# A change to a kernel

A Trainium2 kernel in Tile. Each change is traced through the code before it is run; then its result is given, and at the end why.

## The inputs

From the reference program:

~~~python
D_MODEL = 1024
BATCH = 1
SEQ = 512
DEPTH = 2
CTX_LEN = 256
GRID_W = 64
FOURIER_WIDTH = D_MODEL // 4
N_FOURIER_HEADS = 4
FOURIER_HEAD_DIM = FOURIER_WIDTH // N_FOURIER_HEADS
V_HEAD_DIM = 64
QK_NOPE_DIM = 64
QK_ROPE_DIM = 32
QK_HEAD_DIM = QK_NOPE_DIM + QK_ROPE_DIM
N_MLA_HEADS = (D_MODEL - FOURIER_WIDTH) // V_HEAD_DIM
MLA_WIDTH = N_MLA_HEADS * V_HEAD_DIM
Q_LORA_RANK = 384
KV_LORA_RANK = 128
MIX_WIDTH = FOURIER_WIDTH + MLA_WIDTH
IN_PROJ_WIDTH = FOURIER_WIDTH + Q_LORA_RANK + KV_LORA_RANK + QK_ROPE_DIM
D_FF = 2816
CONV_WIDTH = 3
ROPE_THETA = 10000.0
NORM_EPS = 1e-6
Q_BLOCK = 128
SOFTMAX_SCALE = QK_HEAD_DIM ** -0.5
N_MOD = 6
kernel_name = "hybrid_fourier_mla_convffn_dit"
_drawn_inputs = setup_inputs
def setup_inputs(seed: int = 0) -> dict:
    key = jax.random.key(seed)
    ks = jax.random.split(key, 24)
    f32 = jnp.float32
    def nrm(k, shape, scale):
        return jax.random.normal(k, shape, f32) * scale
    def gain(k, shape):
        return 1.0 + 0.02 * jax.random.normal(k, shape, f32)
    L, D = DEPTH, D_MODEL
    return {
        "x": jax.random.normal(ks[0], (BATCH, SEQ, D), f32),
        "c": jax.random.normal(ks[1], (BATCH, D), f32),
        "ctx": jax.random.normal(ks[2], (BATCH, CTX_LEN, D), f32),
        "c_ctx": jax.random.normal(ks[3], (D,), f32),
        "w_ada": nrm(ks[4], (L, D, N_MOD * D), 0.5 * D ** -0.5),
        "b_ada": nrm(ks[5], (L, N_MOD * D), 0.02),
        "g_mix": gain(ks[6], (L, D)),
        "w_in": nrm(ks[7], (L, D, IN_PROJ_WIDTH), D ** -0.5),
        "w_fourier": nrm(ks[8], (L, FOURIER_WIDTH, FOURIER_WIDTH), FOURIER_WIDTH ** -0.5),
        "b_fourier": nrm(ks[9], (L, FOURIER_WIDTH), 0.02),
        "g_q_a": gain(ks[10], (L, Q_LORA_RANK)),
        "w_q_b": nrm(ks[11], (L, Q_LORA_RANK, N_MLA_HEADS * QK_HEAD_DIM), Q_LORA_RANK ** -0.5),
        "g_kv_a": gain(ks[12], (L, KV_LORA_RANK)),
        "w_kv_b": nrm(ks[13], (L, KV_LORA_RANK, N_MLA_HEADS * (QK_NOPE_DIM + V_HEAD_DIM)), KV_LORA_RANK ** -0.5),
        "w_out": nrm(ks[14], (L, MIX_WIDTH, D), MIX_WIDTH ** -0.5),
        "g_ffn": gain(ks[15], (L, D)),
        "w_up": nrm(ks[16], (L, D, 2 * D_FF), D ** -0.5),
        "w_dw": nrm(ks[17], (L, CONV_WIDTH, 2 * D_FF), CONV_WIDTH ** -0.5),
        "b_dw": nrm(ks[18], (L, 2 * D_FF), 0.02),
        "w_down": nrm(ks[19], (L, D_FF, D), D_FF ** -0.5),
        "g_final": gain(ks[20], (D,)),
    }
def setup_inputs(seed=0):
    import zlib
    import numpy as np
    out = dict(_drawn_inputs(seed))
    spreads = {}
    factors = {'ctx': 4.223,
     'g_mix': 8.0,
     'b_fourier': 8.0,
     'g_q_a': 8.0,
     'g_kv_a': 8.0,
     'g_ffn': 6.201,
     'b_dw': 6.966,
     'g_final': 2.95}
    for name, (base, spread) in spreads.items():
        noise = np.random.default_rng([zlib.crc32(name.encode()), seed]).standard_normal(out[name].shape)
        drawn = base * np.exp(spread * noise) if base else spread * noise
        out[name] = __import__('jax').numpy.asarray(drawn.astype(out[name].dtype))
    for name, factor in factors.items():
        out[name] = (out[name] * factor).astype(out[name].dtype)
    return out
~~~

## The kernel

This version passes the check below. Parts that the changes do not touch are left out, as marked.

~~~python
from contextlib import ExitStack
import numpy as np
import concourse.bass as bass
from concourse import mybir
from concourse.masks import make_identity
F32 = mybir.dt.float32
F32R = mybir.dt.float32r
AF = mybir.ActivationFunctionType
ALU = mybir.AluOpType
AX = mybir.AxisListType
DRAM = bass.MemoryType.DRAM
PSUM = bass.MemoryType.PSUM
P = 128
D = 1024
KD = D // P
NL, NC, NT = 512, 256, 768
DEPTH = 2
GRID_W = 64
FW = 256
HD = 64
ROPE = 32
QK = 96
NH = 12
NPAIR = NH // 2
QR = 384
D_FF = 2816
NFF = D_FF // P
EPS = 1e-6
SM_SCALE = float(QK ** -0.5)
THETA = 10000.0
LAT = (0, NL)
CTX = (NL, NT)
FULL = (0, NT)
V_BADA, V_GMIX, V_GFFN, V_GQ, V_GKV, V_BF = 0, 48, 56, 64, 67, 68
NVEC = 70
V_DW, V_BDW, NDW = 0, 132, 176
NF = 258
NFC = 130
def f(ap):
    return ap.bitcast(F32)
def bc(ap, n):
    return ap.unsqueeze(len(ap.shape)).to_broadcast(list(ap.shape) + [n])
class Emit:
    def __init__(self, ctx, tc, A):
        self.tc, self.nc, self.A = tc, tc.nc, A
        nc = self.nc
        e = ctx.enter_context
        self.cp = e(tc.tile_pool(name="cp", bufs=1))
        self.sb = e(tc.tile_pool(name="sb", bufs=1))
        self.ps = e(tc.tile_pool(name="ps", bufs=1, space=PSUM))
        self.dr = e(tc.tile_pool(name="dr", bufs=1, space=DRAM))
        self.uid = 0
    NB = 2
    def nm(self, s):
        self.uid += 1
        return f"{s}_{self.uid}"
    SLOTS = {"H": 16, "x": 8, "q": 8, "k": 8, "v": 6, "p": 9, "qs": 2, "wr": 3, "wh": 4, "wl": 4}
    def t(self, tag, dt=F32, shape=None):
        return self.sb.tile(shape or [P, NT], dt, name=self.nm(tag), tag=tag, bufs=self.SLOTS[tag])
    def big(self):
        return self.ps.tile([P, 1024], F32, name=self.nm("big"), tag="big", bufs=2)
    def sm(self):
        return self.ps.tile([P, 512], F32, name=self.nm("sm"), tag="sm", bufs=4)
    def weight(self, src, nk, m=P, heng="act", leng="dve", tags=("wh", "wl")):
        nc = self.nc
        raw = self.t("wr", F32, [P, nk, m])
        nc.sync.dma_start(out=raw, in_=src)
        step = max(1, 512 // m)
        parts = []
        for i, k0 in enumerate(range(0, nk, step)):
            k1 = min(nk, k0 + step)
            wh = self.t(tags[0], F32R, [P, k1 - k0, m])
            wl = self.t(tags[1], F32R, [P, k1 - k0, m])
            pick = lambda e: e if isinstance(e, str) else e[i % len(e)]
            self.split(wh, wl, raw[:, k0:k1, :], pick(heng), pick(leng))
            parts.append((wh, wl))
        return [(parts[k // step][0][:, k % step, :], parts[k // step][1][:, k % step, :]) for k in range(nk)]
    def split(self, h, l, x, heng="act", leng="dve"):
        nc = self.nc
        if heng == "act":
            nc.scalar.copy(out=h, in_=x)
        elif heng == "dve":
            nc.vector.tensor_copy(out=h, in_=x)
        else:
            nc.gpsimd.tensor_scalar(out=h, in0=x, scalar1=1.0, scalar2=1.0, op0=ALU.mult, op1=ALU.mult)
        eng = nc.vector if leng == "dve" else nc.gpsimd
        eng.tensor_tensor(out=l, in0=x, in1=f(h), op=ALU.subtract)
    def mm3(self, out, w, x, start, stop):
        mm = self.nc.tensor.matmul
        (wh, wl), (xh, xl) = w, x
        mm(out, wh, xh, start=start, stop=False)
        mm(out, wh, xl, start=False, stop=False)
        mm(out, wl, xh, start=False, stop=stop)
    def consts(self):
        nc, A = self.nc, self.A
        cp = self.cp
        self.cc = cp.tile([P, KD, 2], F32, name="cc")
        nc.sync.dma_start(out=self.cc, in_=A["c2"])
        self.sc = cp.tile([P, KD, 32], F32, name="sc")
        nc.vector.memset(self.sc, 0.0)
        nc.scalar.activation(out=self.sc[:, :, 0:2], in_=self.cc, func=AF.Silu)
        self.vec = []
        self.mod = []
        self.A1 = []
        self.A2 = []
        self.gq = []
        for l in range(DEPTH):
            self.vec.append(cp.tile([P, NVEC], F32, name=f"vec{l}"))
            self.mod.append(cp.tile([P, 48, 2], F32, name=f"mod{l}"))
            self.A1.append(cp.tile([P, KD, 2], F32, name=f"a1_{l}"))
            self.A2.append(cp.tile([P, KD, 2], F32, name=f"a2_{l}"))
            self.gq.append(cp.tile([P, 3], F32, name=f"gq{l}"))
        nc.sync.dma_start(out=self.vec[0], in_=A["vec"][0])
        self.ident = cp.tile([P, P], F32, name="ident")
        make_identity(nc, self.ident)
        self.ones = cp.tile([P, P], F32, name="ones")
        nc.vector.memset(self.ones, 1.0)
    def late_consts(self):
        nc, A, cp = self.nc, self.A, self.cp
        self.rope = cp.tile([P, 2, NL], F32, name="rope")
        self.tc.keep_in_program_order(nc.sync.dma_start(out=self.rope, in_=A["rope"]))
        nc.sync.dma_start(out=self.vec[1], in_=A["vec"][1])
        self.gfin = cp.tile([P, KD], F32, name="gfin")
        nc.sync.dma_start(out=self.gfin, in_=A["g_final"])
        for l in range(DEPTH):
            nc.vector.tensor_scalar(out=self.gq[l], in0=self.vec[l][:, V_GQ:V_GQ + 3], scalar1=SM_SCALE, scalar2=None, op0=ALU.mult)
    def ada(self, l, ch, tags):
        nc = self.nc
        ws = []
        for k in range(KD):
            w = self.t(tags[k % (len(tags) - 1)], F32, [P, 512])
            nc.sync.dma_start(out=w, in_=self.A["w_ada"][l, ch, k])
            ws.append(w)
        def run():
            acc = self.sm()
            for k in range(KD):
                g = k % 4
                nc.tensor.matmul(acc[32 * g:32 * g + 32, :], self.sc[:, k, :], ws[k], start=k < 4, stop=k >= 4)
            r = self.t(tags[-1], F32, [P, 512])
            nc.scalar.copy(out=r, in_=acc)
            return lambda: fin(r)
        def fin(r):
            tp = self.sm()
            for q in range(4):
                nc.tensor.transpose(out=tp[:, q * P:(q + 1) * P], in_=r[:, q * P:(q + 1) * P], identity=self.ident)
            c0 = 4 * ch
            m = self.mod[l][:, c0:c0 + 4, :]
            view = tp.rearrange("p (q j s) -> p q s j", q=4, j=4)[:, :, 0:2, :]
            nc.vector.tensor_reduce(out=m, in_=view, axis=AX.X, op=ALU.add)
# ... lines 150 to 154 left out
            else:
                return
            nc.vector.scalar_tensor_tensor(out=a[:, o:o + w, :], in0=m[:, :w, :], scalar=1.0, in1=bc(self.vec[l][:, v + o:v + o + w], 2), op0=ALU.add, op1=ALU.mult)
        return run
    def ada_rows(self):
        nc, A = self.nc, self.A
        cut = NT
        tiles = [(0, c) for c in range(40, 48)] + [(1, c) for c in range(48)]
        groups = [tiles[i:i + 3] for i in range(0, len(tiles), 3)]
        hold = {}
        def start():
            c0, c1, rest = (self.t("p") for _ in range(3))
            for s, c in enumerate((c0, c1)):
                nc.sync.dma_start(out=c, in_=A["c_row"][s:s + 1, :cut].to_broadcast([P, cut]))
                nc.sync.dma_start(out=rest[:, 256 * s:256 * s + 256], in_=A["c_row"][s:s + 1, cut:].to_broadcast([P, D - cut]))
            for c in (c0, c1, rest[:, :512]):
                nc.scalar.activation(out=c[:, :], in_=c[:, :], func=AF.Silu)
            hold["c"] = [(c0, rest[:, 0:256]), (c1, rest[:, 256:512])]
        def load(gi):
            n = len(groups[gi])
            ws = [self.t("p") for _ in range(n)]
            tail = self.t("p", F32, [P, 3, D - cut])
            nc.sync.dma_start(out=tail[:, :n, :], in_=A["w_ada_t"][gi, :, :n, cut:])
            for j in range(n):
                nc.sync.dma_start(out=ws[j], in_=A["w_ada_t"][gi, :, j, :cut])
            hold["w"] = [(ws[j], tail[:, j, :]) for j in range(n)]
        def dots(gi):
            n = len(groups[gi])
            part = self.sb.tile([P, 2, 3, 2], F32, name=self.nm("part"), tag="part", bufs=2)
            ws = hold.pop("w")
            junk = self.t("p")
            for j in range(n):
                l, c = groups[gi][j]
                for s in range(1 if l == 1 and c >= 16 else 2):
                    for q in range(2):
                        w = ws[j][q]
                        dot = nc.vector.scalar_tensor_tensor(out=junk[:, :w.shape[-1]], in0=w, scalar=1.0, in1=hold["c"][s][q], op0=ALU.mult, op1=ALU.mult, accum_out=part[:, q, j, s:s + 1])
                        self.tc.keep_in_program_order(dot)
            i = 0
            while i < n:
                l, c = groups[gi][i]
                both = not (l == 1 and c >= 16)
                m = len([g for g in groups[gi][i:] if g[0] == l and (not (l == 1 and g[1] >= 16)) == both])
                e = 2 if both else 1
                mod = self.mod[l][:, c:c + m, :e]
                nc.vector.tensor_tensor(out=mod, in0=part[:, 0, i:i + m, :e], in1=part[:, 1, i:i + m, :e], op=ALU.add)
                nc.vector.tensor_tensor(out=mod, in0=mod, in1=bc(self.vec[l][:, V_BADA + c:V_BADA + c + m], e), op=ALU.add)
                i += m
        def job(i):
            if i == 0:
                start()
            if i > 0:
                dots(i - 1)
            if i < len(groups):
                load(i)
            else:
                for a, c, v, e in ((self.A1[1], 8, V_GMIX, 2), (self.A2[1], 32, V_GFFN, 1)):
                    nc.vector.scalar_tensor_tensor(out=a[:, :, :e], in0=self.mod[1][:, c:c + KD, :e], scalar=1.0, in1=bc(self.vec[1][:, v:v + KD], e), op0=ALU.add, op1=ALU.mult)
        return [lambda i=i: job(i) for i in range(len(groups) + 1)]
    def stat_begin(self, cnt):
        return {"acc": None, "n": 0, "cnt": cnt}
    def sq_add(self, st, xk):
        nc = self.nc
# ... lines 218 to 223 left out
            nc.vector.scalar_tensor_tensor(out=sq, in0=st["acc"], scalar=eps, in1=sq, op0=ALU.add, op1=ALU.add)
            st["acc"] = sq
        else:
            nc.vector.tensor_tensor(out=st["acc"], in0=st["acc"], in1=sq, op=ALU.add)
        st["n"] += 1
    def stat_end(self, st):
        nc = self.nc
        acc, cnt = st["acc"], st["cnt"]
        n = acc.shape[-1]
        if st["n"] == 1:
            nc.vector.tensor_scalar(out=acc, in0=acc, scalar1=EPS * cnt / P, scalar2=None, op0=ALU.add)
        s = self.sm()[:, :n]
        nc.tensor.matmul(s, self.ones, acc, start=True, stop=True)
        y = self.t("p")[:, :n]
        u = self.t("p")[:, :n]
        nc.scalar.activation(out=y, in_=s, func=AF.Ln, scale=1.0 / cnt)
        nc.scalar.activation(out=y, in_=y, func=AF.Exp, scale=-0.5)
        nc.scalar.activation(out=u, in_=y, func=AF.Square)
        nc.vector.scalar_tensor_tensor(out=u, in0=s, scalar=-0.5 / cnt, in1=u, op0=ALU.mult, op1=ALU.mult)
        nc.vector.scalar_tensor_tensor(out=y, in0=u, scalar=1.5, in1=y, op0=ALU.add, op1=ALU.mult)
        return y
    def norm_apply(self, x, rstd, seg, a, b, s, H, keep=False):
        nc = self.nc
        lo, hi = seg
        n = hi - lo
        for k in range(KD):
            v = self.t("qs")[:, :n]
            nc.vector.scalar_tensor_tensor(out=v, in0=x[k][:, lo:hi], scalar=a[:, k, s:s + 1], in1=rstd, op0=ALU.mult, op1=ALU.mult)
            h, l = H[k]
            nc.scalar.activation(out=h[:, lo:hi], in_=v, func=AF.Identity, bias=b[:, k, s:s + 1])
            nc.vector.scalar_tensor_tensor(out=l[:, lo:hi], in0=v, scalar=b[:, k, s:s + 1], in1=f(h)[:, lo:hi], op0=ALU.add, op1=ALU.subtract)
            if keep:
                nc.gpsimd.tensor_scalar(out=x[k][:, lo:hi], in0=v, scalar1=1.0, scalar2=b[:, k, s:s + 1], op0=ALU.mult, op1=ALU.add)
    def affine(self, x, k0, k1, s, seg, H):
        nc = self.nc
        lo, hi = seg
        for k in range(k0, k1):
            h, l = H[k]
            c = 4 * (k // 2) + 2 + k % 2
            a, b = self.A1[0][:, k, s:s + 1], self.mod[0][:, c, s:s + 1]
            xk = x[k][:, lo:hi]
            nc.scalar.activation(out=h[:, lo:hi], in_=xk, func=AF.Identity, scale=a, bias=b)
            eng = nc.vector if k % 2 == 0 else nc.gpsimd
            eng.tensor_scalar(out=xk, in0=xk, scalar1=a, scalar2=b, op0=ALU.mult, op1=ALU.add)
            nc.vector.tensor_tensor(out=l[:, lo:hi], in0=xk, in1=f(h)[:, lo:hi], op=ALU.subtract)
    def norm_x(self, x, seg):
        lo, hi = seg
        st = self.stat_begin(D)
        for k in range(KD):
            self.sq_add(st, x[k][:, lo:hi])
        return self.stat_end(st)
    def hl(self, tag):
        return self.t(tag, F32R), self.t(tag, F32R)
    def xs(self, p, lo, hi):
        return p[0][:, lo:hi], p[1][:, lo:hi]
    def group(self, names, l):
        accs = {}
        for n in names:
            segs = [LAT] if l == 1 and n[0] in "qf" else [LAT, CTX]
            if n not in ("q1", "f0") or len(names) == 2:
                b = self.big()
                accs[n] = [(b[:, lo:hi], lo, hi) for lo, hi in segs], [(b[:, :segs[-1][1]], 0, segs[-1][1])]
            else:
                pc = [(self.sm()[:, :hi - lo], lo, hi) for lo, hi in segs]
                accs[n] = pc, pc
        return accs
    def feed(self, accs, ws, H, ks, segs=(LAT, CTX)):
        for k in ks:
            for n in accs:
                for acc, lo, hi in accs[n][0]:
                    if (lo, hi) in segs:
                        self.mm3(acc, ws[n][k], self.xs(H[k], lo, hi), k == 0, k == KD - 1)
# ... lines 296 to 345 left out
        for lo, hi in segs:
# ... lines 347 to 356 left out
    def rot(self, raw):
        nc = self.nc
        sh = self.t("p")
        nc.vector.stream_shuffle(out=sh[:, :NL], in_=raw[:, :NL], mask=[(i + 16) % 32 for i in range(32)])
        nc.vector.tensor_tensor(out=sh[:, :NL], in0=sh[:, :NL], in1=self.rope[:, 1, :], op=ALU.mult)
        nc.gpsimd.tensor_tensor(out=raw[:, :NL], in0=raw[:, :NL], in1=self.rope[:, 0, :], op=ALU.mult)
        nc.vector.tensor_tensor(out=raw[:, :NL], in0=raw[:, :NL], in1=sh[:, :NL], op=ALU.add)
    def dft_c(self):
        raw, h, l = self.t("qs", F32, [P, 256]), self.t("v", F32R, [P, 256]), self.t("v", F32R, [P, 256])
        self.nc.sync.dma_start(out=raw, in_=self.A["dft_c"])
        self.split(h, l, raw)
        return h, l
    def dft_tabs(self, s, th, tl):
        src = self.A["dft_x"] if s else self.A["dft_l"]
        n, half = src.shape[0], src.shape[-1]
        tabs = []
        for i in range(n):
            raw = self.t("qs", F32, [P, 2, half])
            self.nc.sync.dma_start(out=raw, in_=src[i])
            h, l = self.t(th, F32R, [P, 2, half]), self.t(tl, F32R, [P, 2, half])
            self.split(h, l, raw)
            tabs.append((h, l))
        return tabs
    def fourier(self, l, o, segs, mix):
# ... lines 381 to 384 left out
        for lo, hi in segs:
# ... lines 386 to 389 left out
            AB = []
# ... lines 391 to 423 left out
    def attention(self, l, o, segs, mix, fillers):
# ... lines 425 to 427 left out
        K = {}
# ... lines 429 to 434 left out
        Q = {}
        def fresh(c):
            K[c], Q[c] = self.hl("k"), self.hl("q")
            r = slice(64, 128) if c % 2 == 0 else slice(0, 64)
            for dst, src in zip(K[c], krs):
                nc.gpsimd.tensor_scalar(out=dst[r, :], in0=f(src)[r, :], scalar1=1.0, scalar2=1.0, op0=ALU.mult, op1=ALU.mult)
            if c:
                r = slice(rope_at[c] ^ 32, (rope_at[c] ^ 32) + 32)
                o = rope_at[c]
                zero = self.ident[r, o:o + 32].unsqueeze(1).to_broadcast([32, nq // 32, 32])
                for dst in Q[c]:
                    nc.gpsimd.tensor_scalar(out=dst[r, :nq].rearrange("p (a b) -> p a b", b=32), in0=zero, scalar1=1.0, scalar2=1.0, op0=ALU.mult, op1=ALU.mult)
        def heads(w, xin, dst, cuts):
            for lo, hi in cuts:
                acc = self.sm()[:, :hi - lo]
                for k in range(len(xin)):
                    self.mm3(acc, w[k], self.xs(xin[k], lo, hi), k == 0, k == len(xin) - 1)
                for j in range(2):
                    h, lw = dst[j]
                    r = slice(64 * j, 64 * j + 64)
                    nc.scalar.copy(out=h[r, lo:hi], in_=acc[r])
                    nc.vector.tensor_tensor(out=lw[r, lo:hi], in0=acc[r], in1=f(h)[r, lo:hi], op=ALU.subtract)
# ... lines 457 to 476 left out
        def scores(p, qt):
            q0 = qt * P
            Pn = []
            k0, nk = (0, NT) if q0 < NL else (NL, NC)
            for j in range(2):
                c = 2 * (p % 2) + j
                r = rows[c]
                (kh, kl), (qh, ql) = K[c], Q[c]
                if nk == NT:
                    b = self.big()
                    ranges = ((0, 512), (512, 768))
                else:
                    b = self.sm()
                    ranges = ((0, 256),)
                for lo, hi in ranges:
                    self.mm3(b[:, lo:hi], (qh[r, q0:q0 + P], ql[r, q0:q0 + P]), (kh[r, k0 + lo:k0 + hi], kl[r, k0 + lo:k0 + hi]), True, True)
                st = self.sb.tile([P, 4], F32, name=self.nm("st"), tag="st", bufs=6)
                nc.vector.tensor_reduce(out=st[:, 0:1], in_=b[:, :nk], axis=AX.X, op=ALU.max, negate=True)
                e = self.t("p")
                nc.scalar.activation(out=e[:, :nk], in_=b[:, :nk], func=AF.Exp, bias=st[:, 0:1], accum_out=st[:, 1:2])
                nc.vector.reciprocal(out=st[:, 2:3], in_=st[:, 1:2])
                nc.gpsimd.tensor_scalar(out=e[:, :nk], in0=e[:, :nk], scalar1=st[:, 2:3], scalar2=1.0, op0=ALU.mult, op1=ALU.mult)
                Pn.append(e)
            return p, qt, Pn, k0 // P, nk // P
        PT = {}
        def av(u):
# ... lines 503 to 507 left out
            for j in range(2):
                for g, i0 in enumerate(range(0, nt, 3)):
                    n = min(nt, i0 + 3) - i0
                    tp = self.sm()[:, :n * P].rearrange("p (i q) -> p i q", q=P)
                    for i in range(n):
                        nc.tensor.transpose(out=tp[:, i, :], in_=Pn[j][:, (i0 + i) * P:(i0 + i + 1) * P], identity=self.ident)
                    eng = nc.scalar.copy if g == 0 else nc.vector.tensor_copy
                    eng(out=PT[j][g][:, :n, c:c + P], in_=tp)
            if c == 0:
                return
            acc = self.sm()[:, :2 * P]
            for i in range(nt):
                for j in range(2):
                    hd = (2 * p + j) * HD
                    nc.tensor.matmul(acc[64 * j:64 * j + 64], V[t0 + i][:, hd:hd + HD], PT[j][i // 3][:, i % 3, :], start=i == 0, stop=i == nt - 1)
            h, lw = mix[2 + p]
            q = slice((qt - 1) * P, (qt + 1) * P)
            nc.scalar.copy(out=h[:, q], in_=acc)
            nc.vector.tensor_tensor(out=lw[:, q], in0=acc, in1=f(h)[:, q], op=ALU.subtract)
        project(0)
        ahead = [scores(0, qt) for qt in range(1)]
        self.fourier(l, o, segs, mix)
        wv = [self.weight(A["w_v"][l, i], 1, 384)[0] for i in range(2)]
        V = []
        for tt in range(NT // P):
            v = self.t("v")
            for i in range(2):
                acc = self.sm()[:, :384]
                self.mm3(acc, self.xs(ckv, tt * P, tt * P + P), wv[i], True, True)
                (nc.scalar.copy if i == 0 else nc.vector.tensor_copy)(out=v[:, i * 384:i * 384 + 384], in_=acc)
            V.append(v)
        pend = []
        nqt = nq // P
        for p in range(NPAIR):
            mix[2 + p] = self.hl("H")
            for qt in range(nqt):
                u = ahead.pop(0) if ahead else scores(p, qt)
                if qt == 1 and p + 1 < NPAIR:
                    project(p + 1)
                if len(pend) >= 2:
                    av(pend.pop(0))
                pend.append(u)
                if fillers:
                    fillers.pop(0)()
        while pend:
            av(pend.pop(0))
    def load_x(self, segs, srcs):
        x = [self.t("x") for _ in range(KD)]
        for k in range(KD):
            for (lo, hi), src in zip(segs, srcs):
                self.nc.sync.dma_start(out=x[k][:, lo:hi], in_=src[:, k, :])
        return x
    def ln_exp(self):
        self.tc.keep_in_program_order(self.nc.scalar.preload_act_table_set("natural_log_exp_and_others"))
    def strm(self, lo):
        return 0 if lo < NL else 1
    def project_x(self, load, nk, src, gate, x, segs, done, tick=lambda m: None, stagger=False):
        nc = self.nc
        st = [self.stat_begin(D) for _ in segs] if done else None
        nb = self.NB
        order = [(m, (0, 1)) for m in range(nb)]
        order += [(m, (0,)) for m in range(nb, 8)] + [(m, (1,)) for m in range(7, nb - 1, -1)]
        if not done:
            order = [(m, tuple(range(len(segs)))) for m in range(KD)]
        ws = {}
        late = []
        def flush():
            while late:
                s, xm = late.pop(0)
                self.sq_add(st[s], xm)
                if st[s]["n"] == KD:
                    done(s, self.stat_end(st[s]))
        if stagger:
            order = order[2:]
            accs = {}
            for m in range(2):
                ws[m] = load(m, ("wh", "wl"))
                for s, (lo, hi) in enumerate(segs):
                    acc = accs[m, s] = self.sm()[:, :hi - lo]
                    for k in range(nk - 1):
                        self.mm3(acc, ws[m][k], self.xs(src(k), lo, hi), k == 0, False)
            for m in range(2):
                for s, (lo, hi) in enumerate(segs):
                    self.mm3(accs[m, s], ws[m][nk - 1], self.xs(src(nk - 1), lo, hi), False, True)
                    xm = x[m][:, lo:hi]
                    c = self.strm(lo)
                    nc.vector.scalar_tensor_tensor(out=xm, in0=accs[m, s], scalar=gate[:, m, c:c + 1], in1=xm, op0=ALU.mult, op1=ALU.add)
                tick(m)
        for m, ss in order:
            if m not in ws:
                ws = {**{a: b for a, b in ws.items() if a == m - 1}, m: load(m, ("v", "v") if done and m < 6 and ss == (1,) and m % 2 else ("wh", "wl"))}
            wide = self.big() if m == 0 and done else None
            for s in ss:
                lo, hi = segs[s]
                acc = wide[:, lo:hi] if wide is not None else self.sm()[:, :hi - lo]
                for k in range(nk):
                    self.mm3(acc, ws[m][k], self.xs(src(k), lo, hi), k == 0, k == nk - 1)
                xm = x[m][:, lo:hi]
                c = self.strm(lo)
                nc.vector.scalar_tensor_tensor(out=xm, in0=acc, scalar=gate[:, m, c:c + 1], in1=xm, op0=ALU.mult, op1=ALU.add)
                if done:
                    flush()
                    late.append((s, xm))
            tick(m)
        flush()
    def w_out(self, l, mix, x, segs, done):
        load = lambda m, tags: self.weight(self.A["w_out"][l, m], KD, leng=("dve", "pool"), tags=tags)
        self.project_x(load, KD, lambda k: mix[k], self.mod[l][:, 16:24, :], x, segs, done)
    def pre_up(self, l):
        return {i: [self.weight(self.A["w_up"][l, i, gv], KD, heng="pool", leng="pool", tags=("q", "k")) for gv in range(2)] for i in range(1 if l == 0 else 2)}
    def ffn_first(self, l, x, H, fillers, pre, done, xs_dr):
        nc, A = self.nc, self.A
        vec = self.sb.tile([P, NDW], F32, name=self.nm("dw"), tag="dw", bufs=1)
        nc.sync.dma_start(out=vec, in_=A["dw"][l])
        gt = self.mod[l][:, 40:48, :]
        segs = (LAT, CTX)
        HF = NT // 2
        G, dram = {}, {}
        resident = range(16, NFF)
        def dw(gv, i, t):
            ft = gv * NFF + i
            return vec[:, V_DW + t * 44 + ft:V_DW + t * 44 + ft + 1]
        def bdw(gv, i):
            ft = gv * NFF + i
            return vec[:, V_BDW + ft:V_BDW + ft + 1]
        def gated(i, ys):
            nc.vector.tensor_tensor(out=ys[1], in0=ys[0], in1=ys[1], op=ALU.mult)
            if i in resident:
                G[i] = (self.t("q", F32R), self.t("k", F32R))
                self.split(*G[i], ys[1])
            else:
                dram[i] = self.dr.tile([P, NT], F32, name=self.nm("g"))
                nc.sync.dma_start(out=dram[i], in_=ys[1])
        def up(i):
            ws = pre.get(i) or [self.weight(A["w_up"][l, i, gv], KD) for gv in range(2)]
            bs = []
            for gv in range(2):
                if i % 2 == 0:
                    b = self.big()
                    bs.append([b[:, lo:hi] for lo, hi in segs])
                else:
                    bs.append([self.sm()[:, :hi - lo] for lo, hi in segs])
            for s, sg in enumerate(segs):
                for k in range(KD):
                    for gv in range(2):
                        self.mm3(bs[gv][s], ws[gv][k], self.xs(H[k], *sg), k == 0, k == KD - 1)
            ys = []
            for gv in range(2):
# ... lines 656 to 665 left out
        H = [H[k] for k in range(KD)]
        half = lambda t, c: [(h[:, c * HF:c * HF + HF], lw[:, c * HF:c * HF + HF]) for h, lw in t]
        B = {"11": half(H[:4], 0), "21": half(H[4:], 0), "22": half(H[4:], 1), "T1": half(H[:4], 1), "T2": [], "T3": [], "T4": []}
        first = []
        def combos():
            for j in range(4):
# ... lines 672 to 678 left out
                nc.vector.tensor_tensor(out=t4, in0=t2, in1=b21, op=ALU.add)
                first.append(t1)
                for n, src, tag, leng in (("T2", t2, "x", "dve"), ("T3", t3, "x", "pool"), ("T4", t4, "qk"[j % 2], "dve")):
                    o = self.t(tag, F32R, [P, 2, HF])
                    self.split(o[:, 0, :], o[:, 1, :], src, leng=leng)
                    B[n].append((o[:, 0, :], o[:, 1, :]))
        def combos_last():
            for (h, lw), src in zip(B["T1"], first):
                self.split(h, lw, src)
        def sums(i):
            gate, val = (self.t("wr", F32, [P, 2, 4 * P]) for _ in range(2))
            for gv, raw in enumerate((gate, val)):
                nc.sync.dma_start(out=raw, in_=A["w_up"][l, i, gv].rearrange("p (a k) m -> p a (k m)", a=2))
            a11, a12, a21, a22 = gate[:, 0, :], gate[:, 1, :], val[:, 0, :], val[:, 1, :]
            add = lambda o, a, b: nc.gpsimd.tensor_tensor(out=o, in0=a, in1=b, op=ALU.add)
            s1, s2 = (self.t("qs", F32, [P, 4 * P]) for _ in range(2))
            W = {}
            def sp(n, src, leng):
                wh, wl = self.t("wh", F32R, [P, 4 * P]), self.t("wl", F32R, [P, 4 * P])
                self.split(wh, wl, src, leng=leng)
                W[n] = [(wh[:, j * P:j * P + P], wl[:, j * P:j * P + P]) for j in range(4)]
            add(s1, a21, a22)
            sp("11", a11, "dve")
            add(s2, s1, a11)
            sp("s2", s2, "pool")
            sp("12", a12, "dve")
            add(a21, a21, a11)
            sp("s3", a21, "pool")
            add(a12, a12, s2)
            sp("s1", s1, "pool")
            sp("22", a22, "pool")
            sp("s4", a12, "pool")
            return W
        def up7(i):
            W = sums(i)
            us = [self.t("v") for _ in range(2)]
            u11, u12, u21, u22 = (us[g][:, c * HF:c * HF + HF] for g in range(2) for c in range(2))
            v, wide = nc.vector, []
            def prod(a, b):
                if a in ("s1", "22"):
                    if not wide:
                        t = self.big()
                        wide.extend((t[:, 512:512 + HF], t[:, :HF]))
                    acc = wide.pop()
                else:
                    acc = self.sm()[:, :HF]
                for j in range(4):
                    self.mm3(acc, W[a][j], B[b][j], j == 0, j == 3)
                return acc
            nc.scalar.copy(out=u11, in_=prod("11", "11"))
            v.tensor_tensor(out=u12, in0=prod("s2", "T2"), in1=u11, op=ALU.add)
            v.tensor_tensor(out=u11, in0=prod("12", "21"), in1=u11, op=ALU.add)
            v.tensor_tensor(out=u21, in0=prod("s3", "T3"), in1=u12, op=ALU.add)
            p5 = prod("s1", "T1")
            v.scalar_tensor_tensor(out=u22, in0=p5, scalar=-1.0, in1=u21, op0=ALU.mult, op1=ALU.subtract)
            v.tensor_tensor(out=u12, in0=p5, in1=u12, op=ALU.add)
            v.tensor_tensor(out=u21, in0=prod("22", "T4"), in1=u21, op=ALU.subtract)
            v.tensor_tensor(out=u12, in0=prod("s4", "22"), in1=u12, op=ALU.add)
            ys = []
            for gv in range(2):
                u, y = us[gv], self.t("v")
                nc.scalar.activation(out=y[:, 1:NT], in_=u[:, 0:NT - 1], func=AF.Identity, bias=bdw(gv, i), scale=dw(gv, i, 0))
                nc.scalar.copy(out=y[:, 0:NL + 1:NL], in_=bdw(gv, i).to_broadcast([P, 2]))
                v.scalar_tensor_tensor(out=y, in0=u, scalar=dw(gv, i, 1), in1=y, op0=ALU.mult, op1=ALU.add)
                v.memset(u[:, NL:NL + 1], 0.0)
                v.scalar_tensor_tensor(out=y[:, 0:NT - 1], in0=u[:, 1:NT], scalar=dw(gv, i, 2), in1=y[:, 0:NT - 1], op0=ALU.mult, op1=ALU.add)
                if gv == 0:
                    nc.scalar.activation(out=y, in_=y, func=AF.Silu)
                ys.append(y)
            gated(i, ys)
        def down(g0, g1, last, stagger=False):
            load = lambda m, tags: self.weight(A["w_down"][l, m, :, g0:g1, :], g1 - g0, leng=("dve", "pool") if last else "pool", tags=tags)
            self.project_x(load, g1 - g0, lambda k: G[g0 + k], gt, x, segs, done if last else None, lambda m: tick(m % 8 < 7 and not last), stagger)
        def tick(due):
            if due and fillers:
                fillers.pop(0)()
        up(0)
        combos()
        up(1)
        combos_last()
        for i in range(2, NFF):
            up7(i)
            tick(i in (4, 6, 8, 10, 12, 14, 16, 18, 20))
        x[:] = [self.t("x") for _ in range(KD)]
        for k in range(KD):
            nc.sync.dma_start(out=x[k], in_=xs_dr[:, k, :])
        def fetch(ids, th, tl):
            for i in ids:
                raw = self.t("v")
                nc.sync.dma_start(out=raw, in_=dram[i])
                G[i] = (self.t(th, F32R), self.t(tl, F32R))
                self.split(*G[i], raw, leng="pool")
        fetch(range(0, 8), "H", "H")
        down(16, NFF, False, True)
        fetch(range(8, 16), "q", "k")
        down(0, 8, False)
        while fillers:
            fillers.pop(0)()
        self.ln_exp()
        down(8, 16, True)
    def ffn(self, l, x, H, segs, fillers, pre, done):
        nc = self.nc
        vec = self.sb.tile([P, NDW], F32, name=self.nm("dw"), tag="dw", bufs=1)
        nc.sync.dma_start(out=vec, in_=self.A["dw"][l])
        gt = self.mod[l][:, 40:48, :]
        streams = [LAT, CTX] if segs[-1][1] == NT else [LAT]
        nt = segs[-1][1]
        G = {}
        groups = [(0, 7), (7, 14), (14, 22)]
        def up(i, pre):
            ys, bs = [], []
            ws = pre or [self.weight(self.A["w_up"][l, i, gv], KD) for gv in range(2)]
            for gv in range(2):
                if i % 2 == 0:
                    b = self.big()
                    bs.append({s: b[:, s[0]:s[1]] for s in streams})
                else:
                    bs.append({s: self.sm()[:, :s[1] - s[0]] for s in streams})
            loops = [(gv, k) for k in range(KD) for gv in range(2)] if i == 0 else [(gv, k) for gv in range(2) for k in range(KD)]
            def mms(gv, k, sg):
                s = streams[self.strm(sg[0])]
                self.mm3(bs[gv][s][:, sg[0] - s[0]:sg[1] - s[0]], ws[gv][k], self.xs(H[k], *sg), k == 0, k == KD - 1)
            if pre:
                for sg in segs:
# ... lines 803 to 809 left out
            for gv in range(2):
                ft = gv * NFF + i
                y = self.t("v")
                dw = lambda t: vec[:, V_DW + t * 44 + ft:V_DW + t * 44 + ft + 1]
                for s in streams:
                    s0, s1 = s
# ... lines 816 to 828 left out
        def down(g0, g1, last):
            load = lambda m, tags: self.weight(self.A["w_down"][l, m, :, g0:g1, :], g1 - g0, leng=("dve", "pool") if last else "dve", tags=tags)
            self.project_x(load, g1 - g0, lambda k: G[g0 + k], gt, x, segs if last or len(streams) == 2 else [LAT], done if last else None, lambda m: tick(m in (2, 5)))
        def tick(due):
            if due and fillers:
                fillers.pop(0)()
        nxt = 0
        for gi, (g0, g1) in enumerate(groups):
            lastg = gi == len(groups) - 1
            while nxt < min(NFF, g1 + (0 if lastg else 1)):
                up(nxt, pre.get(nxt))
                nxt += 1
                tick(nxt % 4)
            if lastg:
                while fillers:
                    fillers.pop(0)()
                self.ln_exp()
                down(g0, g1, True)
                return
            down(g0, g1, False)
    def program(self):
        nc, A = self.nc, self.A
        self.consts()
        x = [self.t("x") for _ in range(KD)]
        idx = {"kv": 0, "q0": 1, "q1": 2, "q2": 3}
        def begin(s, seg, src):
            lo, hi = seg
            for k in range(KD):
                nc.sync.dma_start(out=x[k][:, lo:hi], in_=src[:, k, :])
            rstd = self.norm_x(x, seg)
            for k in range(KD):
                eng = nc.gpsimd if k % 4 == 3 else nc.vector
                eng.tensor_tensor(out=x[k][:, lo:hi], in0=x[k][:, lo:hi], in1=rstd, op=ALU.mult)
        self.ln_exp()
        begin(0, LAT, A["xT"])
        H = [self.hl("H") for _ in range(KD)]
        first = ("kv", "q0")
        runs = [self.ada(0, 0, "qkv")]
        pre = {n: self.weight(A["w_in"][0, idx[n]], KD, leng="pool") for n in first}
        runs.append(self.ada(0, 1, "qkv"))
        begun = self.group(first, 0)
        for i in range(2):
            ks = range(2 * i, 2 * i + 2)
# ... lines 872 to 888 left out
        self.late_consts()
        spill = None
        for l in range(DEPTH):
            first = l == 0
            segs = [LAT, CTX] if first else [LAT]
            fl = self.ada_jobs(0, range(4, 8), "qkq") if first else []
            o = self.w_in(l, H, pre, fl, begun if first else {})
            while fl:
                fl.pop(0)()
            mix = {m: self.hl("H") for m in range(2)}
            fl = self.ada_jobs(0, range(8, 10), "HH") if first else []
            self.attention(l, o, segs, mix, fl)
            x = self.load_x(segs, [A["xT"], A["ctxT"]] if first else [spill])
            fsegs = segs if first else [(0, 256), (256, 512)]
            pre = self.pre_up(l)
            xs_dr = self.dr.tile([P, KD, NT], F32, name="xs_dr") if first else None
            def normed(s, rstd):
                if first:
                    lo, hi = fsegs[s]
                    for k in range(KD):
                        nc.sync.dma_start(out=xs_dr[:, k, lo:hi], in_=x[k][:, lo:hi])
                self.norm_apply(x, rstd, fsegs[s], self.A2[l], self.mod[l][:, 24:32, :], s if first else 0, mix, first)
            self.w_out(l, mix, x, fsegs, normed)
            nxt = {}
            def next_layer(s, rstd):
                if s == 0:
                    nxt["H"] = [self.hl("H") for _ in range(KD)]
                self.norm_apply(x, rstd, fsegs[s], self.A1[1], self.mod[1][:, 0:8, :], s, nxt["H"])
                if s == 0:
                    nxt["spill"] = self.dr.tile([P, KD, NL], F32, name="spill")
                    for k in range(KD):
                        nc.sync.dma_start(out=nxt["spill"][:, k, :], in_=x[k][:, :NL])
            def final(s, rstd):
                lo, hi = fsegs[s]
                for k in range(0, KD, 2):
                    y = self.t("p")[:, :2 * (hi - lo)].rearrange("p (j n) -> p j n", j=2)
                    for j in range(2):
                        nc.vector.scalar_tensor_tensor(out=y[:, j, :], in0=x[k + j][:, lo:hi], scalar=self.gfin[:, k + j:k + j + 1], in1=rstd, op0=ALU.mult, op1=ALU.mult)
                    nc.sync.dma_start(out=A["out"][:, k:k + 2, lo:hi], in_=y)
            fl = self.ada_rows() if first else []
            if first:
                self.ffn_first(l, x, mix, fl, pre, next_layer, xs_dr)
            else:
                self.ffn(l, x, mix, fsegs, fl, pre, final)
            if first:
                H, pre, spill = nxt["H"], {}, nxt["spill"]
    def ada_jobs(self, l, chunks, tags):
        hold = {}
        def job(c):
            fin = hold.pop("fin", None)
            if fin:
                fin()
            run = hold.pop("run", None)
            if run:
                hold["fin"] = run()
            if c is not None:
                hold["run"] = self.ada(l, c, tags)
        return [lambda c=c: job(c) for c in list(chunks) + [None, None]]
def dft_tables(n):
    half = n // 2 + 2
    i = np.arange(n)[:, None] * np.arange(half)[None, :]
    ang = 2.0 * np.pi * (i % n) / n
    sc = 1.0 / np.sqrt(n)
    t = np.stack([np.cos(ang) * sc, np.sin(ang) * sc], axis=1)
    t[:, :, n // 2 + 1:] = 0.0
    return t.astype(np.float32).reshape(n // P, P, 2, half)
def shape_constants():
    k = np.arange(HD)
    ang = 2.0 * np.pi * ((k[:, None] * k[None, :]) % HD) / HD
    c = np.zeros((P, 256), np.float64)
    for g in range(2):
# ... lines 960 to 966 left out
    q = np.tile(np.arange(GRID_W, dtype=np.float32), rows)
    a = np.concatenate([r[:, None] * inv, q[:, None] * inv], axis=-1).astype(np.float32)
    cos, sin = np.cos(a.astype(np.float64)).T, np.sin(a.astype(np.float64)).T
    rope = np.stack([np.concatenate([cos, cos]), np.concatenate([-sin, sin])], axis=1)
    rope = np.tile(rope, (4, 1, 1)).astype(np.float32)
# ... lines 972 to 977 left out
def mtiles(w, k):
    n = w.shape[-1] // P
    return w.reshape(DEPTH, k, P, n, P).transpose(0, 3, 2, 1, 4)
def feat(v):
    return v.reshape(-1, P).T
def layout(i):
# ... lines 984 to 993 left out
    a["w_ada_t"] = cols.reshape(D, -1, 3, P).transpose(1, 3, 2, 0)
    a["c_row"] = np.concatenate([i["c"], i["c_ctx"][None]], axis=0)
    order = [perm + list(range(2 * KD, 48)), list(range(48))]
    a["vec"] = np.stack([np.concatenate([
        feat(i["b_ada"][l])[:, order[l]], feat(i["g_mix"][l]), feat(i["g_ffn"][l]), feat(i["g_q_a"][l]),
        feat(i["g_kv_a"][l]), feat(i["b_fourier"][l])], axis=1) for l in range(DEPTH)])
    a["dw"] = np.stack([np.concatenate([feat(i["w_dw"][l]), feat(i["b_dw"][l])], axis=1) for l in range(DEPTH)])
# ... lines 1001 to 1003 left out
    q = i["w_q_b"].reshape(DEPTH, QR, NH, QK)
    order = [4 * g + h for g in range(NH // 4) for h in (3, 1, 0, 2)]
    q = np.concatenate([q[..., :64].reshape(DEPTH, QR, 768), q[:, :, order, 64:].reshape(DEPTH, QR, 384)], axis=-1)
    a["w_q"] = mtiles(q, 3)
    kv = i["w_kv_b"].reshape(DEPTH, P, NH, 128)
    a["w_k"] = kv[..., :64].reshape(DEPTH, P, NPAIR, P).transpose(0, 2, 1, 3)
    a["w_v"] = kv[..., 64:].reshape(DEPTH, P, 2, 384).transpose(0, 2, 1, 3)
    a["w_four"] = mtiles(i["w_fourier"], 2)
    a["w_out"] = mtiles(i["w_out"], KD)
    a["w_up"] = mtiles(i["w_up"], KD).reshape(DEPTH, 2, NFF, P, KD, P).transpose(0, 2, 1, 3, 4, 5)
    a["w_down"] = mtiles(i["w_down"], NFF)
    a["g_final"] = feat(i["g_final"])
    return {k: np.ascontiguousarray(v) for k, v in a.items()}
def kernel(**inputs):
# ... lines 1018 to 1020 left out
    arrays = layout(inputs)
    nc = bacc.Bacc("TRN2", target_bir_lowering=False, num_devices=1)
    A = {}
    for name, v in arrays.items():
        A[name] = nc.dram_tensor(f"in_{name}", v.shape, mybir.dt.from_np(v.dtype), kind="ExternalInput").ap()
    A["out"] = nc.dram_tensor("out_0", (P, KD, NL), F32, kind="ExternalOutput").ap()
    with tile.TileContext(nc, schedule_with_timeline_sim=True) as tc, ExitStack() as ctx:
        Emit(ctx, tc, A).program()
    r = run_bass_kernel_spmd(nc, [{f"in_{k}": v for k, v in arrays.items()}], core_ids=[0])
# ... lines 1030 to 1032 left out
~~~

## The check

Each version is built for the chip and then run in the instruction-level simulator with its race detector on. The run must end, and the outputs must be finite and agree with the reference within bounds. A version can fail by a data race, a semaphore race, a deadlock, NaN or inf, wrong values, a read of memory that it has not written, or a refusal by the build. The simulator fills memory that was never written with NaN and refuses most reads of bytes that still belong to an earlier tile. Tile gives a tile its slot at its first write; tiles of one tag take their slots in the order in which the code first writes them, while other ready work may be reordered; a deadlock over slots is found when the kernel is built. The race detector takes semaphore waits and drains, with what follows from them, as order. Queue order serves between TensorE's matmuls and transposes, except in the row-tile case below; on another engine it does not order a compute instruction's write after an earlier compute instruction's read, whatever the distance. It also counts as data races, when nothing orders them, two engines on one PSUM bank and 32-partition quadrant, reads included; two matmuls from different row tiles of one tiling mode into one bank and quadrant; and two Pool instructions in which different Q7 cores both read or both write the same 16 partitions, the cores being counted from each operand's start partition. A wait on an engine's compute instruction covers its earlier compute instructions. Most reads of SBUF or PSUM bytes last written under another tensor's name are refused, padding included.

## Change 1, to the kernel above

~~~diff
--- before.py
+++ after.py
@@ -170,10 +170,12 @@
             for c in (c0, c1, rest[:, :512]):
                 nc.scalar.activation(out=c[:, :], in_=c[:, :], func=AF.Silu)
             hold["c"] = [(c0, rest[:, 0:256]), (c1, rest[:, 256:512])]
+        early = 5
         def load(gi):
             n = len(groups[gi])
-            ws = [self.t("p") for _ in range(n)]
-            tail = self.t("p", F32, [P, 3, D - cut])
+            tags = "kqkq" if gi < early else "pppp"
+            ws = [self.t(tags[j]) for j in range(n)]
+            tail = self.t(tags[3], F32, [P, 3, D - cut])
             nc.sync.dma_start(out=tail[:, :n, :], in_=A["w_ada_t"][gi, :, :n, cut:])
             for j in range(n):
                 nc.sync.dma_start(out=ws[j], in_=A["w_ada_t"][gi, :, j, :cut])
@@ -182,7 +184,7 @@
             n = len(groups[gi])
             part = self.sb.tile([P, 2, 3, 2], F32, name=self.nm("part"), tag="part", bufs=2)
             ws = hold.pop("w")
-            junk = self.t("p")
+            junk = self.t("q" if gi < early else "p")
             for j in range(n):
                 l, c = groups[gi][j]
                 for s in range(1 if l == 1 and c >= 16 else 2):
@@ -578,17 +580,19 @@
                 if st[s]["n"] == KD:
                     done(s, self.stat_end(st[s]))
         if stagger:
-            order = order[2:]
+            order = order[3:]
             accs = {}
-            for m in range(2):
+            for m in range(3):
                 ws[m] = load(m, ("wh", "wl"))
+                wide = self.big() if m == 0 else None
                 for s, (lo, hi) in enumerate(segs):
-                    acc = accs[m, s] = self.sm()[:, :hi - lo]
-                    for k in range(nk - 1):
+                    acc = accs[m, s] = self.sm()[:, :hi - lo] if m else wide[:, lo:hi]
+                    for k in range(4):
                         self.mm3(acc, ws[m][k], self.xs(src(k), lo, hi), k == 0, False)
-            for m in range(2):
+            for m in range(3):
                 for s, (lo, hi) in enumerate(segs):
-                    self.mm3(accs[m, s], ws[m][nk - 1], self.xs(src(nk - 1), lo, hi), False, True)
+                    for k in range(4, nk):
+                        self.mm3(accs[m, s], ws[m][k], self.xs(src(k), lo, hi), False, k == nk - 1)
                     xm = x[m][:, lo:hi]
                     c = self.strm(lo)
                     nc.vector.scalar_tensor_tensor(out=xm, in0=accs[m, s], scalar=gate[:, m, c:c + 1], in1=xm, op0=ALU.mult, op1=ALU.add)
@@ -610,9 +614,9 @@
                     late.append((s, xm))
             tick(m)
         flush()
-    def w_out(self, l, mix, x, segs, done):
+    def w_out(self, l, mix, x, segs, done, tick):
         load = lambda m, tags: self.weight(self.A["w_out"][l, m], KD, leng=("dve", "pool"), tags=tags)
-        self.project_x(load, KD, lambda k: mix[k], self.mod[l][:, 16:24, :], x, segs, done)
+        self.project_x(load, KD, lambda k: mix[k], self.mod[l][:, 16:24, :], x, segs, done, tick)
     def pre_up(self, l):
         return {i: [self.weight(self.A["w_up"][l, i, gv], KD, heng="pool", leng="pool", tags=("q", "k")) for gv in range(2)] for i in range(1 if l == 0 else 2)}
     def ffn_first(self, l, x, H, fillers, pre, done, xs_dr):
@@ -700,8 +704,8 @@
             add(s1, a21, a22)
             sp("11", a11, "dve")
             add(s2, s1, a11)
+            sp("12", a12, "dve")
             sp("s2", s2, "pool")
-            sp("12", a12, "dve")
             add(a21, a21, a11)
             sp("s3", a21, "pool")
             add(a12, a12, s2)
@@ -726,8 +730,9 @@
                     self.mm3(acc, W[a][j], B[b][j], j == 0, j == 3)
                 return acc
             nc.scalar.copy(out=u11, in_=prod("11", "11"))
+            p2 = prod("12", "21")
             v.tensor_tensor(out=u12, in0=prod("s2", "T2"), in1=u11, op=ALU.add)
-            v.tensor_tensor(out=u11, in0=prod("12", "21"), in1=u11, op=ALU.add)
+            v.tensor_tensor(out=u11, in0=p2, in1=u11, op=ALU.add)
             v.tensor_tensor(out=u21, in0=prod("s3", "T3"), in1=u12, op=ALU.add)
             p5 = prod("s1", "T1")
             v.scalar_tensor_tensor(out=u22, in0=p5, scalar=-1.0, in1=u21, op0=ALU.mult, op1=ALU.subtract)
@@ -758,7 +763,7 @@
         combos_last()
         for i in range(2, NFF):
             up7(i)
-            tick(i in (4, 6, 8, 10, 12, 14, 16, 18, 20))
+            tick(i in (5, 8, 11, 14, 17, 20))
         x[:] = [self.t("x") for _ in range(KD)]
         for k in range(KD):
             nc.sync.dma_start(out=x[k], in_=xs_dr[:, k, :])
@@ -908,7 +913,9 @@
                     for k in range(KD):
                         nc.sync.dma_start(out=xs_dr[:, k, lo:hi], in_=x[k][:, lo:hi])
                 self.norm_apply(x, rstd, fsegs[s], self.A2[l], self.mod[l][:, 24:32, :], s if first else 0, mix, first)
-            self.w_out(l, mix, x, fsegs, normed)
+            fl = self.ada_rows() if first else []
+            ticks = iter(range(99))
+            self.w_out(l, mix, x, fsegs, normed, lambda m: fl.pop(0)() if first and next(ticks) < 6 else None)
             nxt = {}
             def next_layer(s, rstd):
                 if s == 0:
@@ -925,7 +932,6 @@
                     for j in range(2):
                         nc.vector.scalar_tensor_tensor(out=y[:, j, :], in0=x[k + j][:, lo:hi], scalar=self.gfin[:, k + j:k + j + 1], in1=rstd, op0=ALU.mult, op1=ALU.mult)
                     nc.sync.dma_start(out=A["out"][:, k:k + 2, lo:hi], in_=y)
-            fl = self.ada_rows() if first else []
             if first:
                 self.ffn_first(l, x, mix, fl, pre, next_layer, xs_dr)
             else:
~~~

### Trace

1. Hunks in order.
 - `load`: groups 0 to 4 move from tag `p` to `k`,`q`,`k` for weights and `q` for the tail. Later groups stay on `p`.
 - `dots`: junk on `q` for groups 0 to 4, otherwise on `p`.
 - `stagger`: three m values instead of two. m=0 takes `big`, m=1,2 take `sm`. The k loop is cut at 4.
 - `w_out`: gains `tick`.
 - `sums`: `sp("12")` goes before `sp("s2")`.
 - `up7`: the product "12" is issued before "s2".
 - Ticks in `ffn_first`: six, at i = 5, 8, 11, 14, 17, 20.
 - `program`: `ada_rows` is created before `w_out`, and six of its jobs run inside it.

2. Operands of `load`. Tags `k`, `q` and `p` default to [P, 768]. The tail [P,3,256] is also 768 elements. `ws[j]` receives `:cut` = 768 columns and the tail 256. Every byte that the dots read is written: for n = 2 only `tail[:, :n]` is written, and only j < n is read. Shapes close.

3. Do `q` and `k` have room? `pre_up(0)` holds one i and two gv. With nk = 8, m = 128, step 4, each weight has two parts, so 4 `q` and 4 `k` are held until `up(0)`. Load 0 takes 2 `k` and 2 `q`, reaching 6 and 6. dots(0) takes junk `q`, 7. load(1) needs two `q`: one is free and the others come back once dots(0) ends, which precedes it and waits on nothing later. Jobs 2 to 4 repeat this. Job 5 runs dots(4) inside `w_out`, so no early weight tile outlives it. These tags close.

4. Staggered `down(16, 22)`: nk = 6, so each m has parts of 4 and 2, two `wh` and two `wl`. Three m values make six tiles for four slots. Is that a cycle? The first loop runs `range(4)`, which is part 0 only. m=0 takes slots a, b and m=1 takes c, d. m=2 part 0 takes a after m=0's first matmuls, and its part 1 takes c after m=1's. Three part-1 tiles and one part-0 tile remain: four. It closes.

5. PSUM there: m=0 has `wide[:, 0:512]` and `wide[:, 512:768]`, in separate 2 KiB banks. m=1 and 2 take four `sm` tiles, exactly the four slots. `k == 0` starts each and `k == nk - 1` stops each. Open groups share no bank, so no two share a bank and quadrant, which the Trainium skill's PSUM page forbids where each uses first_mm. `order[3:]` is m = 3..7, since `done` is None. It closes.

6. `sums`/`up7`: weight order is now 11, 12, s2, s3, s1, 22, s4, and products run in the same order. `sp("12", a12)` reads a12 before `add(a12, a12, s2)` overwrites it. `p2` holds one more `sm` of four. u12 reads u11 before u11 is rewritten, as earlier. It closes.

7. Job count: tiles 8 + 48 = 56, groups of three give 19, so 20 jobs. Six run in `w_out`, six in `up7`, and the eight left fit into the ticks of the two downs. All finish before `down(8, 16, True)`. The lambda is guarded by `first`, so layer 1 never pops its empty list. It closes.

8. Now `p`, nine slots, within `w_out`. `order` is m=0,1 with (0,1), m=2..7 with (0,), then m=7..2 with (1,). Ticks fall after each entry, so entries 0 to 5 run jobs 0 to 5. Job 0 takes three `p`: `c0, c1, rest`, held in `hold["c"]`, `c0` and `rest` until dots(18). Job 5 calls `load(5)`. 5 < `early` = 5 is false, so it takes three weights and a tail: four `p`. Their reader is dots(5), in job 6, at `tick(i in (5, ...))` of `ffn_first`. From entry 5 to that point seven `p` slots are pinned and two remain.

9. What asks for `p` in between? At entry 5 both statistics are open: `st[0]` and `st[1]` have accumulators. `sq_add` with n ≥ 2 needs a further `sq` beside `st["acc"]`. Its allocation lies in the left-out lines, so its tag is not shown. If it is `p`, the demand is 3 + 4 + 2 + 1 = 10 against 9. Then `sq` waits for load(5)'s tiles, whose reader dots(5) takes junk from `p`, after `sq` in the tag's order: a cycle. If the accumulators are on another tag, `stat_end` takes only `y` and `u` from `p`: 7 + 2 = 9, which fits.

10. Which tag could it be? `qs` has two slots, and two accumulators with a square need three, so `qs` cannot serve the passing `w_out`. `v` is partly used there for weights (four tiles for odd m < 6 of the second stream), which would leave two. `p` is the tag of `y` and `u`, and of much scratch. This is inference, not a printed line.

11. A second demand follows before i = 5: `combos` makes t1 to t4, and `first` keeps four t1 until `combos_last`. The allocation is left out as well. `x` is filled by T2 and T3 (eight tiles). If t1 lies in `p`, the four survivors alone exceed the two free slots. In the earlier version the first filler ran at i = 4, after `combos_last`, so `p` was unencumbered by these jobs both here and in `w_out`.

12. Data order: the new accesses are tiles under Tile's dependency tracking, so no race is apparent. `mod[0]` columns 40..47 and `mod[1]` are written long before their readers. Silu on ScalarE in `w_out` costs table switches but changes no value.

13. Weighing: the races, shapes, PSUM and weights close. The risk is the four `p` tiles of load(5), filled in `w_out` and read only at i = 5, with three more pinned. Two free slots do not suffice if either the squares or t1 live in `p`, and the printed tags make that likely. The forecast is a slot deadlock found at the build, with the left-out lines as the reservation.

Verdict before the run: it deadlocks (chance of passing: 27 in 100).

### Result

The version deadlocked.

~~~text
DeadlockException: Deadlock detected!
Tile dw_2723_13070 (needed by I-13071, InstDMACopy from kernel.py::787) is waiting for a slot of tag 'dw' of pool 'sb' (bufs=1); all of that tag's slots are held by dw_1027_4608.
Tile p_964_4235 (needed by I-4236, InstActivation from kernel.py::221) is waiting for a slot of tag 'p' of pool 'sb' (bufs=9); all of that tag's slots are held by p_884_3836, p_885_3837, p_886_3838, p_899_3918, p_912_3981, p_954_4191, p_955_4192, p_956_4193, p_957_4194.
Tile v_1004_4476 (needed by I-4478, InstTensorCopy from kernel.py::81) is waiting for a slot of tag 'v' of pool 'sb' (bufs=6); all of that tag's slots are held by v_1002_4472, v_1003_4473, v_988_4394, v_989_4395, v_990_4398, v_991_4399.
Tile wh_1009_4511 (needed by I-4513, InstTensorCopy from kernel.py::81) is waiting for a slot of tag 'wh' of pool 'sb' (bufs=4); all of that tag's slots are held by wh_959_4201, wh_961_4205, wh_995_4433, wh_997_4437.
Tile wr_1058_4796 (needed by I-4797, InstDMACopy from kernel.py::67) is waiting for a slot of tag 'wr' of pool 'sb' (bufs=3); all of that tag's slots are held by wr_1001_4470, wr_1008_4509, wr_1053_4786.
If the tiles on a line above must be live at the same time, raise bufs= for their tag or give some of them another tag.
  line 1033, in kernel: with tile.TileContext(nc, schedule_with_timeline_sim=True) as tc, ExitStack() as ctx:
~~~

## Trying a fix

Step 9 found it. Tile p_964 is the next square, and the nine holders are p_884 to p_886 (c0, c1, rest), p_899 and p_912 (likely the two accumulators) and p_954 to p_957 (load(5)). `early = 5` misses the sixth load that w_out runs.

~~~diff
--- before.py
+++ after.py
@@ -171,5 +171,5 @@
                 nc.scalar.activation(out=c[:, :], in_=c[:, :], func=AF.Silu)
             hold["c"] = [(c0, rest[:, 0:256]), (c1, rest[:, 256:512])]
-        early = 5
+        early = 6
         def load(gi):
             n = len(groups[gi])
~~~

Load(5) moves to `k` and `q`, so `w_out` needs at most 3 + 2 + 1 + 2 = 8 of nine `p` slots. Its two tiles per tag, beside the four of `pre_up` or two of T4, fit eight, and dots(5) at i = 5 frees them before the resident G tiles. The risk is `combos`, whose t1 to t4 may lie in `p` beside the three pinned tiles. That allocation is left out. Chance of passing: 77 in 100.

The patched version passed the check.

The run confirms that load(5) on `k` and `q` removes the deadlock and that `combos` builds beside the three pinned `p` tiles, which does not settle its tag; the patched version was not run on a chip. The patch cures the fault and gives up no job of the change. That `p_899` and `p_912` are the accumulators, and the forecast's risk over `combos`, rested on left-out lines; `c0, c1, rest` and the tiles of load(5) are printed. `next(ticks) < 6` is another place to mend, by lowering it to 5.

## Why change 1 failed

The deciding rule is the slot count: tag `p` has `bufs=9`, and a tile gets its slot at its first write, but when all of the tag's slots are held, only once an earlier tile of the tag has been released. Before the change `ada_rows` had no job in `w_out`; the first ran at i = 4 of `ffn_first`, after the statistics of `w_out` had ended. After the change the next square in `w_out` waits for a tenth slot, while the only reader of load(5)'s four tiles, dots(5), comes later in the code and itself takes a later `p` tile for `junk`.

On a chip. The build stops while the instructions are being ordered, so no program exists and nothing reaches a chip.

The trace in hindsight. Steps 8 and 9 decided it, and both hold.

Steps 9 and 10 rested on the left-out allocation in `sq_add` and inferred its tag. The message settles that the tile needed by the `InstActivation` there is a `p` tile. Step 11 rested on the left-out allocation in `combos`; the message names no such tile. The patched version passed with `c0, c1, rest` still pinned during `combos`, so what `combos` takes from `p` fits beside three tiles. Whether it would have fitted beside the seven that step 11 counts stays open.

The pass also supports the closures in steps 4 to 7, whose lines the patched version keeps. Step 3 covered jobs 0 to 4; in the patched version `load(5)` uses `k` and `q` as well and is held until i = 5, and this too closed.

To carry over. When prefetch jobs are moved into an earlier phase, take the last job run there and add the tiles that it and the jobs before it leave held for a reader in a later phase to that phase's own live tiles of the same tag. Where the old tag has no room for those tiles, a threshold such as `gi < early` must cover every load that is moved, counting that job i loads group i and frees group i - 1.
